# A change to a kernel

A Trainium2 kernel in raw Bass. Each change is traced through the code before it is run; then its result is given, and at the end why.

## The inputs

From the reference program:

~~~python
D_MODEL = 1024
BATCH = 1
SEQ = 128
DEPTH = 1
DEC_BATCH = 1
DEC_SEQ = 512
PAST_LEN = 128
GRID_W = 64
RW_HD = 64
RW_W = D_MODEL // 2
RW_HEADS = RW_W // RW_HD
RW_DECAY_LORA = 64
RW_AAA_LORA = 64
RW_GATE_LORA = 128
RW_DECAY_SCALE = 0.606531
RW_LN_EPS = 64e-5
GLA_HEADS = 4
GLA_V_W = D_MODEL - RW_W
GLA_QK_W = GLA_V_W // 2
GLA_DV = GLA_V_W // GLA_HEADS
GLA_DK = GLA_QK_W // GLA_HEADS
GLA_GK_LORA = 16
GLA_GATE_NORM = 16.0
GLA_CHUNK = 32
N_GROUPS = 4
EXPERTS_PER_GROUP = 4
N_EXPERTS = N_GROUPS * EXPERTS_PER_GROUP
D_EXPERT = 256
TOP_K_IN_GROUP = 2
N_MOD = 6
EPS = 1e-6
IN_SPLITS = (RW_W, RW_W, RW_W, RW_DECAY_LORA, RW_DECAY_LORA, RW_AAA_LORA, RW_AAA_LORA, RW_GATE_LORA,
             GLA_QK_W, GLA_QK_W, GLA_V_W, GLA_V_W, GLA_GK_LORA, GLA_GK_LORA)
D_IN = RW_W * 3 + RW_DECAY_LORA * 2 + RW_AAA_LORA * 2 + RW_GATE_LORA + GLA_QK_W * 2 + GLA_V_W * 2 + GLA_GK_LORA * 2
kernel_name = "bidir_rwkv7_gla_hier_moe_prefix_ctx"
~~~

The reference program's inputs, by name, type and shape:

~~~text
x_prompt: float32 [1, 128, 1024]
x_sample: float32 [1, 512, 1024]
state_rwkv: float32 [1, 1, 2, 8, 64, 64]
state_gla: float32 [1, 1, 2, 4, 64, 128]
c: float32 [1, 1024]
c_ctx: float32 [1024]
norm1_g: float32 [1, 1024]
norm2_g: float32 [1, 1024]
w_ada: float32 [1, 1024, 6144]
b_ada: float32 [1, 6144]
w_in: float32 [1, 1024, 3488]
w_out: float32 [1, 1024, 1024]
rw_conv: float32 [1, 3, 3, 1536]
rw_w0: float32 [1, 2, 512]
rw_w2: float32 [1, 2, 64, 512]
rw_a0: float32 [1, 2, 512]
rw_a2: float32 [1, 2, 64, 512]
rw_g2: float32 [1, 128, 512]
rw_k_k: float32 [1, 512]
rw_k_a: float32 [1, 512]
rw_r_k: float32 [1, 8, 64]
rw_ln_w: float32 [1, 512]
rw_ln_b: float32 [1, 512]
gla_gk2: float32 [1, 2, 16, 256]
gla_gk_b: float32 [1, 2, 256]
gla_norm_g: float32 [1, 128]
moe_w_group: float32 [1, 1024, 4]
moe_b_group: float32 [1, 4]
moe_w_expert: float32 [1, 1024, 16]
moe_b_expert: float32 [1, 16]
moe_w1: float32 [1, 16, 1024, 256]
moe_w3: float32 [1, 16, 1024, 256]
moe_w2: float32 [1, 16, 256, 1024]
final_g: float32 [1024]
~~~

## The kernel

This version passes the check below. Parts that the changes do not touch are left out, as marked.

~~~python
import concourse.bass as bass
from concourse import mybir
from contextlib import ExitStack
def trunk_program(nc, x_prompt, x_sample, state_rwkv, state_gla, c, c_ctx, norm1_g, norm2_g, w_ada, b_ada,
                  w_in, w_out, rw_conv, rw_w0, rw_w2, rw_a0, rw_a2, rw_g2, rw_k_k, rw_k_a, rw_r_k,
                  rw_ln_w, rw_ln_b, gla_gk2, gla_gk_b, gla_norm_g, moe_w_group, moe_b_group,
# ... lines 7 to 12 stand in the diff
    P = 128
    D = x_prompt.shape[2]
    KT = D // P
    CTX = x_prompt.shape[1]
    LAT = x_sample.shape[1]
    NT = (CTX + LAT) // P
    T = CTX + LAT
    GW = 64
    GH = LAT // GW
    RW = rw_ln_w.shape[1]
# ... lines 23 to 31 left out
    NMOD = w_ada.shape[2] // D
    NE = moe_w1.shape[1]
    NG = moe_w_group.shape[2]
    EPG = NE // NG
    F = moe_w1.shape[3]
    FT = F // P
    CH = 64
# ... lines 39 to 48 left out
    ctx = ExitStack()
    with ctx:
        def sb(name, n, parts=P):
            return ctx.enter_context(nc.sbuf_tensor(name, [parts, n], f32))
        def sem(name):
            return ctx.enter_context(nc.semaphore(name))
        SLAB = KT * 512
        RING = 2
# ... lines 57 to 62 left out
        rk_r = sb("rk_r", 2 * RC * T)
        kk_b = sb("kk_b", RC * T)
        vtok_b = sb("vtok_b", NT * RW)
        cl_b = sb("cl_b", 2 * RC * T)
# ... lines 67 to 72 left out
        maskA = sb("maskA", 2 * 3 * HD)
        w2_sb = sb("w2_sb", RW)
# ... lines 75 to 82 left out
        small = sb("small", 128)
        identh = sb("identh", HD)
        ring = region0[:, 0:RING * SLAB].rearrange("p (s k n) -> p s k n", s=RING, k=KT)
# ... lines 86 to 120 left out
        eps6 = small[:, 0:1]
# ... lines 122 to 125 left out
        rstd = small[:, 16:16 + NT]
# ... lines 127 to 155 left out
        for d, reg in enumerate((region0, region1)):
# ... lines 157 to 181 left out
            segs.append(g)
# ... lines 183 to 187 left out
        gbuf = region1[:, 0:6 * D].rearrange("p (v c n) -> p v c n", v=3, c=2)
        xt = region1[:, 6 * D:7 * D]
        ya = region1[:, 7 * D:7 * D + RW]
        rs8 = small[:, 116:124]
        ss1 = small[:, 28:29]
        grs20 = small[:, 84:84 + NT * GH_N]
        sqj = region1[:, 7 * D + RW:7 * D + 2 * RW]
        yT = region1[:, 8 * D:9 * D].rearrange("p (k t) -> p k t", k=KT)
        h2 = region1[:, 9 * D:10 * D]
        lnw = region0[:, RING * SLAB:RING * SLAB + RW]
        lnb = region0[:, RING * SLAB + RW:RING * SLAB + 2 * RW]
        g2_sb = region0[:, RING * SLAB + 2 * RW:RING * SLAB + 3 * RW]
        NR = NG + NE
# ... lines 201 to 211 stand in the diff
        ga2b = region1[:, 4 * D:6 * D].rearrange("p (c n) -> p c n", c=2)
        sg = region1[:, 6 * D:6 * D + 2 * F].rearrange("p (s f) -> p s f", s=2)
        ac = region1[:, 7 * D:7 * D + 2 * F].rearrange("p (s f) -> p s f", s=2)
        aT = region1[:, 8 * D:8 * D + 2 * F].rearrange("p (s f t) -> p s f t", s=2, f=FT)
        NB = 8
        PS = [ctx.enter_context(nc.psum_tensor(f"bank{i}", [P, 512], f32)) for i in range(NB)]
# ... lines 218 to 220 left out
        jobs = [("rows",)]
        for n in range(4):
            jobs += [("ada", n), ("adaT", n)]
        jobs += [("hl", k) for k in range(KT)] + [("hc", 0), ("hc", 1)]
        chan = ["q0", "q1", "g0", "g1"]
        tail = [f"r{i}" for i in range(RC)] + [f"k{i}" for i in range(RC)] + [f"v{i}" for i in range(RC)] + ["lw", "la", "lg"]
        for n in chan:
            jobs += [("pl", n), ("pc", n)]
        jobs += [("vg", t) for t in range(NT)] + [("og", t) for t in range(NT)]
        jobs += [("lgkl",), ("lgkc",)]
        jobs += [("gkl", d, i) for d in range(2) for i in range(GC)] + [("gkc",)]
        for n in tail:
            jobs += [("pl", n), ("pc", n)]
            if n == f"k{RC - 1}":
                jobs += [("kl", i) for i in range(RC)] + [("kc",), ("bonus",)]
            if n == f"v{RC - 1}":
                jobs += [("vt", t) for t in range(NT)]
        for p in range(NT):
            jobs += [("g1", p, d) for d in range(2)]
            for d in range(2):
                jobs += [("goA", p, d), ("gkv", p, d)]
            jobs += [("goB", p, 0), ("goB", p, 1)]
        for d in range(2):
            jobs += [("wl", d, i) for i in range(RC)] + [("wc", d)]
            jobs += [("al", d, i) for i in range(RC)] + [("ac", d)]
        for n in range(4, 2 * NMOD):
            jobs += [("ada", n), ("adaT", n)]
        SEG = ["tA", "tB", "tK"]
        INV = ["D2", "D2t", "D4", "X2", "D4t", "X3", "D8t", "X4", "X4t", "Z1", "X5", "X5t", "Z2", "X6"]
        for p in range(NT):
            if p == 1:
                jobs += [("s0",)]
            for d in range(2):
                jobs += [(n, p, d) for n in ("b0", "k0", "A", "b1", "k1", "tA", "tB", "tK", "AV")]
            for n in INV:
                jobs += [(n, p, d) for d in range(2)]
            for d in range(2):
                jobs += [("WU", p, d, 0), ("WU", p, d, 1)]
            for d in range(2):
                jobs += [("G", p, d, 0), ("G", p, d, 1), ("H", p, d, 0), ("H", p, d, 1)]
            jobs += [("seq", p, d, 0) for d in range(2)]
            jobs += [("seq", p, d, 1) for d in range(2)]
            for d in range(2):
                jobs += [("Ya", p, d), ("Yb", p, d)]
            if p == 0:
                jobs += [("st", 0), ("st", 1)]
        jobs += [("rowb", v, cnd, h) for v in ("ga1", "sc2", "sh2") for cnd in range(2) for h in range(2)]
        for t in range(NT):
# ... lines 269 to 281 stand in the diff
            return PS[J[key] % NB]
        def wait_filled(eng, *key):
            eng.wait_ge(filled, J[key] + 1)
        def wait_result(eng, *key):
            eng.wait_ge(drained[J[key] % NB], J[key] // NB + 1)
# ... lines 287 to 310 left out
        block = ctx.enter_context(nc.Block())
        def steps(eng, chain):
            count = {}
            def tell(ins, s):
                count[s.name] = count.get(s.name, 0) + 1
                ins.then_inc(s, 1)
                eng.wait_ge(s, count[s.name])
            def own(ins):
                tell(ins, chain)
            def out_of(ins, *key):
                ins.then_inc(drained[J[key] % NB], 1)
                eng.wait_ge(drained[J[key] % NB], J[key] // NB + 1)
            return own, tell, out_of
# ... lines 324 to 330 left out
        s_X1 = sem("inverse_start")
        MCUR = [0] + [(p - 1) % 2 for p in range(1, NT)]
        lgkT = kk_b[0:48, 0:T]
        def adarow(n):
            return region0[0:2, RING * SLAB + (n % 2) * 512:RING * SLAB + (n % 2) * 512 + 512]
# ... lines 336 to 342 stand in the diff
            v_ = a2_sb[:, at_:at_ + n_]
            if len(shp) == 2:
                v_ = v_.rearrange("p (t n) -> p t n", t=shp[0])
            if len(shp) == 3:
                v_ = v_.rearrange("p (t n m) -> p t n m", t=shp[0], n=shp[1])
            rt_v[nme] = v_
            at_ += n_
        LAST = {("ada", n): ("ada", n) for n in range(2 * NMOD)}
        LAST.update({"qk": ("pc", "g1"), "vg": ("vg", NT - 1), "og": ("og", NT - 1), "lgk": ("lgkc",), "r": ("pc", f"r{RC - 1}"),
# ... lines 352 to 376 left out
        s_wo = sem("late_loads")
        s_rwdone = sem("rwkv_done")
# ... lines 379 to 381 left out
        s_xt = sem("x_again")
        s_x1 = sem("x1_rows")
        s_x1r = sem("x1_rstd")
        s_h2 = sem("h2_rows")
        s_rg = sem("router_in")
        s_rex = sem("router_exps")
        s_sg = sem("gate_exps")
# ... lines 389 to 400 stand in the diff
            v = ap.unsqueeze(axis)
            shape = list(v.shape)
            shape[axis] = n
            return v.broadcast_to(shape)
# ... lines 405 to 407 left out
        def slab_dmas(sp, i):
            what = slabs[i]
            s = i % RING
            if isinstance(what, tuple):
                n = what[1]
                sp.dma_start(ring[:, s], w_ada_v[:, :, n * 512:(n + 1) * 512]).then_inc(slab_in[s], 16)
# ... lines 414 to 416 left out
            sp.dma_start(ring[:, s, :, 0:n], w_in_v[:, :, lo:lo + n]).then_inc(slab_in[s], 16)
        @block.sync
        def _(sp):
# ... lines 420 to 424 left out
            at = 0
            for src, n in rows1:
                sp.dma_start(region1[at:at + n, 0:P], src).then_inc(s_small, 16)
                at += n
            sp.dma_start(region1[0:NV2, P:2 * P], rw_conv[0].rearrange("i j (r c) -> (i j r) c", c=P)).then_inc(s_small, 16)
            sp.dma_start(region1[0:KT, 2 * P:3 * P], c_ctx.rearrange("(r c) -> r c", c=P)).then_inc(s_small, 16)
            sp.dma_start(region1[KT:2 * KT, 2 * P:3 * P], c[0].rearrange("(r c) -> r c", c=P)).then_inc(s_small, 16)
            sp.dma_start(w2_sb[:, :], rw_w2[0].rearrange("d k n -> (d k) n")).then_inc(s_small, 16)
            sp.dma_start(a2_sb[:, :], rw_a2[0].rearrange("d k n -> (d k) n")).then_inc(s_small, 16)
            sp.dma_start(gk2_sb[0:GKL, :], gla_gk2[0, 0]).then_inc(s_small, 16)
            sp.dma_start(gk2_sb[32:32 + GKL, :], gla_gk2[0, 1]).then_inc(s_small, 16)
            sp.dma_start(x_sb[:, 0], x_prompt[0]).then_inc(s_x, 16)
            for t in range(1, NT):
                sp.dma_start(x_sb[:, t], x_sample[0, (t - 1) * P:t * P, :]).then_inc(s_x, 16)
            for i in range(NS1):
                if i >= RING:
                    wait_filled(sp, *LAST[slabs[i - RING]])
                slab_dmas(sp, i)
            sp.wait_ge(s_gdone, 1)
            for d in range(2):
                sp.dma_start(s0buf[:, d].rearrange("v (h k) -> v h k", h=NH), state_rwkv[0, 0, d].rearrange("h v k -> v h k")).then_inc(s_rin, 16)
            sp.wait_ge(s_rwdone, 1)
            sp.dma_start(lnw, rw_ln_w[0].partition_broadcast(P)).then_inc(s_wo, 16)
            sp.dma_start(lnb, rw_ln_b[0].partition_broadcast(P)).then_inc(s_wo, 16)
            sp.dma_start(g2_sb, rw_g2[0]).then_inc(s_wo, 16)
            sp.dma_start(wr[:, :, 0:NG], moe_w_group[0].rearrange("(k p) n -> p k n", p=P)).then_inc(s_wo, 16)
            sp.dma_start(wr[:, :, NG:NR], moe_w_expert[0].rearrange("(k p) n -> p k n", p=P)).then_inc(s_wo, 16)
            sp.dma_start(br[:, 0:NG], moe_b_group[0].partition_broadcast(P)).then_inc(s_wo, 16)
            sp.dma_start(br[:, NG:NR], moe_b_expert[0].partition_broadcast(P)).then_inc(s_wo, 16)
# ... lines 454 to 473 stand in the diff
            sp.wait_ge(s_ydma, 16 * NT)
        @block.gpsimd
        def _(pool):
            own, tell, _o = steps(pool, s_pool)
            def select(ap, pattern, base, ch, op, fill=0.0):
                own(pool.affine_select(out=ap, in_=ap, compare_op=op, fill=fill, base=base, pattern=pattern, channel_multiplier=ch))
            own(pool.memset(ident[:, :], 0.0))
            select(ident[:, :], [[-1, P]], 0, 1, ALU.not_equal, 1.0)
# ... lines 482 to 486 left out
            own(pool.memset(maskA[:, :], 1.0))
            mk = mask[:, :].rearrange("p (d a i) -> p d a i", d=2, a=2)
            mD = maskD[:, :].rearrange("p (d a i) -> p d a i", d=2, a=2)
            mA = maskA[:, :].rearrange("p (d a i) -> p d a i", d=2, a=3)
            for half in (slice(0, HD), slice(HD, P)):
                select(mk[half, 0, 0], [[1, HD]], -1, -1, ALU.is_ge)
                select(mk[half, 0, 1], [[1, HD]], 0, -1, ALU.is_ge)
                select(mk[half, 1, 0], [[-1, HD]], -1, 1, ALU.is_ge)
                select(mk[half, 1, 1], [[-1, HD]], 0, 1, ALU.is_ge)
                for d in range(2):
                    for a, w in ((0, 16), (1, 32)):
                        v = mA[half, d, a].rearrange("p (n w) -> p n w", w=w)
                        select(v, [[-w, HD // w], [0, w]], 0, 1, ALU.is_ge)
                        select(v, [[w, HD // w], [0, w]], w - 1, -1, ALU.is_ge)
# ... lines 501 to 507 left out
            tell(pool.memset(small[:, 2:3], 1.0), s_const)
# ... lines 509 to 511 left out
            tell(pool.tensor_tensor(yg_b[:, :], yg_b[:, :], cl_b[:, RC * T:2 * RC * T], ALU.mult), s_sig)
# ... lines 513 to 523 left out
            for p in range(NT):
                for d in range(2):
                    g, t = segs[d], PAIRS[p][d]
                    tok = slice(t * P, (t + 1) * P)
                    pool.wait_ge(s_seg, 2 * p + d + 1)
# ... lines 529 to 534 stand in the diff
            def A(out, in_, func=ACT.Copy, **kw):
                return act.activation(out, in_, func, **kw)
            def copy_out(dst, key, src=None, scale=1.0):
                wait_filled(act, *key)
                src = bank(key)[:, :] if src is None else src
                out_of(A(dst, src, scale=scale), *key)
# ... lines 541 to 543 left out
            for t in range(NT):
                own(A(kk_b[:, 0:D], x_sb[:, t], ACT.Square, accum_out=ssum[:, t:t + 1]))
            own(A(rstd, ssum, ACT.Ln, scale=1.0 / D, bias=eps6))
            tell(A(rstd, rstd, ACT.Exp, scale=-0.5), s_xn)
            wait_result(act, "rows")
            tell(A(stmp, vec[:, vcond:vcond + 2 * KT], ACT.Exp, scale=-1.0), s_cond)
            act.wait_ge(s_g1, 1)
            for k in range(0, KT, 2):
                wait_filled(act, "hl", k)
                out_of(A(hT[:, k, P:T], bank(("hl", k))[:, :], ACT.Identity, scale=gscv[:, 0, k, 1:2], bias=modv[:, k, 1:2]), "hl", k)
            wait_filled(act, "hc", 0)
            for k in range(KT // 2):
                ins = A(hT[:, k, 0:P], bank(("hc", 0))[:, k * P:(k + 1) * P], ACT.Identity, scale=gscv[:, 0, k, 0:1], bias=modv[:, k, 0:1])
# ... lines 557 to 559 left out
            for n, i in (("q0", 0), ("q1", 1), ("g0", GC), ("g1", GC + 1)):
                sc = HD ** -0.5 if n[0] == "q" else 1.0
                copy_out(qk_g[:, i, P:T], ("pl", n), scale=sc)
                copy_out(qk_g[:, i, 0:P], ("pc", n), bank(("pc", n))[:, 0:P], scale=sc)
            for t in range(NT):
                copy_out(vg[:, t], ("vg", t))
            act.wait_ge(s_ogx, 1)
            sgm = cl_b[:, RC * T:2 * RC * T]
# ... lines 568 to 633 left out
            for p in range(NT):
# ... lines 635 to 658 left out
                for d in range(2):
                    t = PAIRS[p][d]
                    if first(p, d):
                        if p == 1:
                            act.wait_ge(s_rst, 32)
                        copy_out(yacc[:, t], ("Ya", p, d))
# ... lines 665 to 673 left out
            for v, nme in enumerate(("ga1", "sc2", "sh2")):
                for cnd in range(2):
                    for h in range(2):
                        copy_out(gbuf[:, v, cnd, h * 512:(h + 1) * 512], ("rowb", nme, cnd, h))
            for t in range(NT):
                act.wait_ge(s_y, t + 1)
                own(A(rs8, rs8, ACT.Ln, scale=1.0 / HD, bias=epsln))
                tell(A(rs8, rs8, ACT.Exp, scale=-0.5), s_yr)
                if t >= 1:
                    wait_filled(act, "out", t - 1, 1)
                for j in range(2):
                    copy_out(yT[:, 4 * j:4 * j + 4], ("yT", t, j), bank(("yT", t, j))[:, :].rearrange("p (k t) -> p k t", k=4))
                act.wait_ge(s_x1, t + 1)
                own(A(junk, x1[:, t], ACT.Square, accum_out=ss1))
                own(A(ss1, ss1, ACT.Ln, scale=1.0 / D, bias=eps6))
                tell(A(ss1, ss1, ACT.Exp, scale=-0.5), s_x1r)
                for j in range(2):
                    copy_out(h2T[:, 4 * j:4 * j + 4, t * P:(t + 1) * P], ("hT2", t, j), bank(("hT2", t, j))[:, :].rearrange("p (k t) -> p k t", k=4))
            act.wait_ge(s_rg, 1)
            tell(A(rt_v["ge"], rt_v["gd"], ACT.Exp), s_rex)
            act.wait_ge(s_rg, 2)
            tell(A(rt_v["E"], rt_v["E"], ACT.Exp), s_rex)
# ... lines 696 to 720 stand in the diff
            own, tell, out_of = steps(dve, s_dve)
            TT, TS, STT = dve.tensor_tensor, dve.tensor_scalar, dve.scalar_tensor_tensor
            mk = mask[:, :].rearrange("p (d a i) -> p d a i", d=2, a=2)
            mD = maskD[:, :].rearrange("p (d a i) -> p d a i", d=2, a=2)
            mA = maskA[:, :].rearrange("p (d a i) -> p d a i", d=2, a=3)
            def scan_masks(m):
                own(dve.memset(m, 1.0))
                for d in range(2):
                    at = 0 if d == 0 else CH - 1
                    own(dve.memset(m[:, d].rearrange("p (n i) -> p n i", i=CH)[:, :, at:at + 1], 0.0))
# ... lines 731 to 735 left out
            own(dve.memset(eps6, EPS))
# ... lines 737 to 741 left out
            own(TS(stmp, stmp, 1.0, None, ALU.add))
            own(dve.reciprocal(stmp, stmp))
            tell(TT(scond, stmp, vec[:, vcond:vcond + 2 * KT], ALU.mult), s_condt)
            own(TS(oneka, vec[:, vka:vka + RC], -1.0, 1.0, ALU.mult, ALU.add))
            own(TS(negka, vec[:, vka:vka + RC], -1.0, None, ALU.mult))
# ... lines 747 to 843 left out
            for p in range(NT):
                for d in range(2):
                    g, t = gws[d], PAIRS[p][d]
                    cs = gcl[:, d, :, t * P:(t + 1) * P].rearrange("p c (j i) -> p c j i", j=2)
                    at = CH - 1 if d == 0 else 0
# ... lines 849 to 851 left out
                for d in range(2):
                    g, t = gws[d], PAIRS[p][d]
                    b = bank(("g1", p, d))
                    wait_filled(dve, "g1", p, d)
                    own(TT(g.sT, b[:, 0:4 * HD].rearrange("p (h i) -> p h i", h=GH_N), bc(mk[:, d, 1], 1, GH_N), ALU.mult))
                    out_of(dve.tensor_copy(g.ktok, b[:, 4 * HD:8 * HD].rearrange("p (h i) -> p h i", h=GH_N)), "g1", p, d)
# ... lines 858 to 916 left out
            for p in range(NT):
# ... lines 918 to 922 left out
                for d in range(2):
# ... lines 924 to 935 left out
                    at = HD if d == 0 else 1
# ... lines 937 to 991 left out
            tell(dve.memset(small[:, 2:3], 1.0), s_rwdone)
            dve.wait_ge(s_wo, 160)
            mu8 = small[:, 104:112]
            for t in range(NT):
                cnd = 0 if t == 0 else 1
                y3 = yacc[:, t].rearrange("p (h i) -> p h i", h=NH)
                s3 = sqj.rearrange("p (h i) -> p h i", h=NH)
                own(dve.tensor_reduce(out=mu8, in_=y3, axis=AXX, op=ALU.add))
                own(TS(mu8, mu8, 1.0 / HD, None, ALU.mult))
                own(TT(y3, y3, bc(mu8, 2, HD), ALU.subtract))
                own(TT(s3, y3, y3, ALU.mult))
                tell(dve.tensor_reduce(out=rs8, in_=s3, axis=AXX, op=ALU.add), s_y)
                dve.wait_ge(s_yr, t + 1)
                own(TT(y3, y3, bc(rs8, 2, HD), ALU.mult))
                own(TT(yacc[:, t], yacc[:, t], lnw, ALU.mult))
                own(TT(yacc[:, t], yacc[:, t], lnb, ALU.add))
                own(TT(s3, vtok[:, t].rearrange("p (h i) -> p h i", h=NH), bc(bonus[:, t * NH:(t + 1) * NH], 2, HD), ALU.mult))
# ... lines 1009 to 1011 left out
                for h in range(2):
                    wait_filled(dve, "out", t, h)
                    if h == 0:
                        wait_result(dve, "rowb", "ga1", 1, 1)
                    out_of(TT(x1[:, t, h * 512:(h + 1) * 512], bank(("out", t, h))[:, :], gbuf[:, 0, cnd, h * 512:(h + 1) * 512], ALU.mult), "out", t, h)
                dve.wait_ge(s_xt, 16 * (t + 1))
                tell(TT(x1[:, t], x1[:, t], xt, ALU.add), s_x1)
                dve.wait_ge(s_x1r, t + 1)
# ... lines 1020 to 1025 stand in the diff
                out_of(TT(lgt[:, t], bank(("router", t))[:, 0:NR], br, ALU.add), "router", t)
            gl = lgt[:, :, 0:NG]
            el = lgt[:, :, NG:NR].rearrange("p t (g e) -> p t g e", g=NG)
            R = rt_v
            for j in range(NG):
                own(dve.memset(R["pref"][:, j:j + 1], float(NG - j)))
            def first_max(hot, val, mx):
                own(dve.tensor_reduce(out=mx, in_=val, axis=AXX, op=ALU.max))
                own(TT(hot, val, bc(mx, 2, NG), ALU.is_equal))
                own(TT(hot, hot, bc(R["pref"], 1, NT), ALU.mult))
                own(dve.tensor_reduce(out=R["m"], in_=hot, axis=AXX, op=ALU.max))
                own(TT(hot, hot, bc(R["m"], 2, NG), ALU.is_equal))
            first_max(R["hg"], gl, R["mg"])
            tell(TT(R["gd"], gl, bc(R["mg"], 2, NG), ALU.subtract), s_rg)
            own(TT(R["sel"], el.rearrange("p t g e -> p t e g"), bc(R["hg"], 2, EPG), ALU.mult))
            own(dve.tensor_reduce(out=R["es"], in_=R["sel"], axis=AXX, op=ALU.add))
            first_max(R["h1"], R["es"], R["m1"])
            own(STT(R["es"], R["h1"], -1e30, R["es"], ALU.mult, ALU.add))
            first_max(R["h2"], R["es"], R["m2"])
            tell(TT(R["E"], R["m2"], R["m1"], ALU.subtract), s_rg)
            dve.wait_ge(s_rex, 1)
            own(dve.tensor_reduce(out=R["m"], in_=R["ge"], axis=AXX, op=ALU.add))
            dve.wait_ge(s_rex, 2)
            own(TS(R["w1"], R["E"], 1.0, None, ALU.add))
# ... lines 1050 to 1063 stand in the diff
                    own(dve.reciprocal(sg[:, s], sg[:, s]))
# ... lines 1065 to 1085 stand in the diff
                return pe.matmul(out, lhsT, rhs, start=start, stop=stop)
            def tr(out, in_):
                n = in_.shape[0]
                return pe.transpose(out, in_, ident[0:n, 0:n])
            def open_bank(*key):
                n = J[key]
                assert n == done[0], (key, n, done[0])
                done[0] += 1
                if n >= NB:
                    pe.wait_ge(drained[n % NB], n // NB)
                return PS[n % NB]
# ... lines 1097 to 1102 left out
            def finish(ins):
                ins.then_inc(filled, 1)
# ... lines 1105 to 1108 left out
            def slab(what):
                i = slabs.index(what)
                pe.wait_ge(slab_in[i % RING], 16 * (i // RING + 1))
                return ring[:, i % RING]
# ... lines 1113 to 1115 left out
            tr(b[:, 0:NV1], region1[0:NV1, 0:P])
            tr(b[:, NV1:NV1 + NV2], region1[0:NV2, P:2 * P])
            finish(tr(b[:, vcond:vcond + 2 * KT], region1[0:2 * KT, 2 * P:3 * P]))
# ... lines 1119 to 1217 left out
            for p in range(NT):
# ... lines 1219 to 1233 left out
                for d in range(2):
                    g, t = gws[d], PAIRS[p][d]
                    wait_result(pe, "g1", p, d)
# ... lines 1237 to 1432 left out
            def row_vectors(nme):
                for cnd in range(2):
                    for h in range(2):
                        b = open_bank("rowb", nme, cnd, h)
                        for j in range(4):
                            k = 4 * h + j
                            col = {"ga1": modv[:, 2 * KT + k, cnd:cnd + 1], "sc2": gscv[:, 1, k, cnd:cnd + 1],
                                   "sh2": modv[:, 3 * KT + k, cnd:cnd + 1], "ga2": modv[:, 5 * KT + k, cnd:cnd + 1]}[nme]
                            ins = mm(b[:, j * P:(j + 1) * P], col.broadcast_to([P, P]), ident[:, :])
# ... lines 1442 to 1445 left out
            pe.wait_ge(s_wo, 160)
            for t in range(NT):
                finish(mm(open_bank("gate", t)[:, :], slg[:, t * P:(t + 1) * P], g2_sb))
                wait_result(pe, "gate", t)
                for j in range(2):
                    b = open_bank("yT", t, j)
                    src = ya if j == 0 else yg[:, t]
                    for i in range(4):
                        ins = tr(b[:, i * P:(i + 1) * P], src[:, i * P:(i + 1) * P])
# ... lines 1455 to 1457 left out
                for h in range(2):
                    b = open_bank("out", t, h)
                    for k in range(KT):
                        ins = mm(b[:, :], yT[:, k], ring[:, h, k, :], start=k == 0, stop=k == KT - 1)
                    finish(ins)
                pe.wait_ge(s_h2, t + 1)
                for j in range(2):
                    b = open_bank("hT2", t, j)
                    for i in range(4):
                        ins = tr(b[:, i * P:(i + 1) * P], h2[:, (4 * j + i) * P:(4 * j + i + 1) * P])
                    finish(ins)
                for j in range(2):
                    wait_result(pe, "hT2", t, j)
                b = open_bank("router", t)
                for k in range(KT):
# ... lines 1473 to 1501 stand in the diff
        "moe_w3", "moe_w2", "final_g"]
_OUTS = [((1, 128, 1024), "float32"), ((1, 512, 1024), "float32"), ((1, 1, 2, 8, 64, 64), "float32"), ((1, 1, 2, 4, 64, 128), "float32")]
def kernel(**inputs):
    import numpy as _np
# ... lines 1506 to 1510 left out
    for name in _INS:
        a = _np.ascontiguousarray(inputs[name])
        arrays[f"in_{name}_dram"] = a
        args.append(nc.dram_tensor(f"in_{name}_dram", a.shape, _mybir.dt.from_np(a.dtype), kind="ExternalInput").ap())
    for i, (shape, dtype) in enumerate(_OUTS):
        args.append(nc.dram_tensor(f"out_{i}_dram", shape, _mybir.dt.from_np(_np.dtype(dtype)), kind="ExternalOutput").ap())
# ... lines 1517 to 1519 left out
~~~

## The check

Each version is built for the chip and then run in the instruction-level simulator with its race detector on. The run must end, and the outputs must be finite and agree with the reference within bounds. A version can fail by a data race, a semaphore race, a deadlock, NaN or inf, wrong values, a read of memory that it has not written, or a refusal by the build. The simulator fills memory that was never written with NaN and refuses most reads of bytes that still belong to an earlier tile.

## Change 1, to the kernel above

~~~diff
--- before.py
+++ after.py
@@ -7,6 +7,8 @@
                   moe_w_expert, moe_b_expert, moe_w1, moe_w3, moe_w2, final_g,
                   y_prompt, y_sample, new_state_rwkv, new_state_gla):
     f32 = mybir.dt.float32
+    i32 = mybir.dt.int32
+    u32 = mybir.dt.uint32
     ALU = mybir.AluOpType
     ACT = mybir.ActivationFunctionType
     AXX = mybir.AxisListType.X
@@ -201,11 +203,28 @@
         wr = w2_sb[:, 0:KT * NR].rearrange("p (k n) -> p k n", k=KT)
         br = w2_sb[:, KT * NR:KT * NR + NR]
         lgt = w2_sb[:, 200:200 + NT * NR].rearrange("p (t n) -> p t n", t=NT)
-        cmb = w2_sb[:, 304:304 + NT * NE].rearrange("p (t g e) -> p t g e", t=NT, g=NG)
+        picked = w2_sb[:, 304:304 + NT * NE]
+        picked_v = picked.rearrange("p (t n) -> p t n", t=NT)
+        rtmp = w2_sb[:, 384:384 + NT * NE].rearrange("p (t n) -> p t n", t=NT)
+        slot0 = w2_sb[:, 464:464 + NE]
+        tokid = w2_sb[:, 480:480 + NT]
+        upper = maskA[:, 0:P]
+        ones = maskA[:, P:2 * P]
+        iota = maskA[:, 2 * P:3 * P]
+        onehot = vtok_b[:, 0:2 * NT * P].rearrange("p (j t s) -> p j t s", j=2, t=NT)
         rt = a2_sb[:, :]
         fg = kk_b[:, 0:D]
         junk = kk_b[:, D:2 * D]
         x1 = region3[:, :].rearrange("p (t n) -> p t n", t=NT)
+        xg = rk_r[:, 0:3 * D].rearrange("p (s n) -> p s n", s=3)
+        xgT = rk_r[:, 3 * D:5 * D].rearrange("p (s k t) -> p s k t", s=2, k=KT)
+        yg2 = rk_r[:, 0:4 * D].rearrange("p (s j n) -> p s j n", s=2, j=2)
+        yo = cl_b[:, 0:2 * D].rearrange("p (s n) -> p s n", s=2)
+        idx = ctx.enter_context(nc.sbuf_tensor("slot_tokens", [P, NE], u32))
+        pos = ctx.enter_context(nc.sbuf_tensor("pick_slots", [P, 2 * NT], u32))
+        most = ctx.enter_context(nc.sbuf_tensor("largest_count", [1, 1], i32))
+        h2_dram = nc.dram_tensor("h2_rows_dram", (T, D), f32, kind="Internal").ap()
+        ys_dram = nc.dram_tensor("expert_rows_dram", (NE * P, D), f32, kind="Internal").ap()
         h2T = rk_r[:, :].rearrange("p (k t) -> p k t", k=KT)
         acc = cl_b[:, :].rearrange("p (t n) -> p t n", t=NT)
         w2r = region1[:, 0:4 * D].rearrange("p (s f n) -> p s f n", s=2, f=FT)
@@ -269,13 +288,20 @@
             jobs += [("gate", t), ("yT", t, 0), ("yT", t, 1), ("out", t, 0), ("out", t, 1),
                      ("hT2", t, 0), ("hT2", t, 1), ("router", t)]
         jobs += [("rowb", "ga2", cnd, h) for cnd in range(2) for h in range(2)]
-        moe = []
-        for i in range(NE * NT):
-            moe.append(("ug", i))
-            if i > 0:
-                moe += [("aT", i - 1), ("dn", i - 1, 0), ("dn", i - 1, 1)]
-        moe += [("aT", NE * NT - 1), ("dn", NE * NT - 1, 0), ("dn", NE * NT - 1, 1)]
-        jobs += moe
+        jobs += [("rank",)]
+        for r in range(NT):
+            jobs += [("ids", r)]
+            for e in range(NE):
+                i = r * NE + e
+                if e == 0:
+                    jobs += [("xT", i, 0), ("xT", i, 1)]
+                jobs += [("ug", i)]
+                if e < NE - 1:
+                    jobs += [("xT", i + 1, 0), ("xT", i + 1, 1)]
+                if e > 0:
+                    jobs += [("dn", i - 1, 0), ("dn", i - 1, 1)]
+                jobs += [("aT", i)]
+            jobs += [("dn", i, 0), ("dn", i, 1)]
         J = {k: i for i, k in enumerate(jobs)}
         assert len(J) == len(jobs)
         def bank(key):
@@ -336,7 +362,8 @@
         rt_v, at_ = {}, 0
         for nme, shp in (("pref", (NG,)), ("hg", (NT, NG)), ("mg", (NT,)), ("gd", (NT, NG)), ("ge", (NT, NG)), ("sel", (NT, EPG, NG)),
                          ("es", (NT, EPG)), ("h1", (NT, EPG)), ("h2", (NT, EPG)), ("m", (NT,)), ("m1", (NT,)), ("m2", (NT,)),
-                         ("E", (NT,)), ("w1", (NT,)), ("w2", (NT,))):
+                         ("E", (NT,)), ("w1", (NT,)), ("w2", (NT,)), ("o1", (NT, NE)), ("o2", (NT, NE)), ("rk", (2 * NT,)),
+                         ("ps", (2 * NT,)), ("wt", (2 * NT,)), ("in", (2 * NT,)), ("ib", (2 * NT,)), ("wr", (2 * NT,)), ("mc", (1,))):
             n_ = 1
             for z in shp:
                 n_ *= z
@@ -389,12 +416,33 @@
         s_ac = sem("expert_acts")
         s_w13 = [sem(f"w13_in{i}") for i in range(2)]
         s_w2 = [sem(f"w2_in{i}") for i in range(2)]
-        s_fin = sem("final_rows")
+        s_h2d = sem("h2_stored")
+        s_tri = sem("routing_constants")
+        s_pick = sem("picks_ready")
+        s_most = sem("largest_count_ready")
+        s_oh = sem("slot_onehots")
+        s_idx = sem("slot_tokens_ready")
+        s_xg = [sem(f"gathered{i}") for i in range(3)]
+        s_ys = [sem(f"expert_rows_stored{i}") for i in range(2)]
+        s_moe = sem("experts_done")
+        s_yg = [sem(f"expert_rows_in{i}") for i in range(2)]
+        s_dve2 = sem("vector_last_steps")
+        s_act2 = sem("scalar_last_steps")
+        s_pos = sem("pick_slots_ready")
+        s_comb = sem("expert_rows_added")
+        s_fin = sem("x1_complete")
         s_finr = sem("final_rstd")
         s_yout = sem("y_out")
         s_ydma = sem("y_stored")
         def first(p, d):
             return d == 0 if p == 0 else p < NT - p
+        def rounds(eng, body):
+            body(0)
+            eng.wait_ge(s_most, 1)
+            n = eng.value_load(most[0:1, 0:1], min_val=0, max_val=T)
+            for r in range(1, NT):
+                with eng.If(n > r * P):
+                    body(r)
         def chunk(d, k):
             return k if d == 0 else 1 - k
         def bc(ap, axis, n):
@@ -454,20 +502,27 @@
             sp.dma_start(fg, final_g.partition_broadcast(P)).then_inc(s_wo, 16)
             for h in range(2):
                 sp.dma_start(ring[:, h], w_out_v[:, :, h * 512:(h + 1) * 512]).then_inc(s_wo, 16)
+            sp.dma_start(xt, x_prompt[0]).then_inc(s_xt, 16)
             for t in range(NT):
-                if t >= 1:
-                    sp.wait_ge(s_x1, t)
-                sp.dma_start(xt, x_prompt[0] if t == 0 else x_sample[0, (t - 1) * P:t * P, :]).then_inc(s_xt, 16)
-            for e in range(NE):
-                s = e % 2
-                if e < 2:
-                    wait_filled(sp, "router", NT - 1)
-                    sp.wait_ge(s_h2, NT)
-                else:
-                    wait_filled(sp, "dn", (e - 1) * NT - 1, 1)
-                sp.dma_start(ring[:, s, :, 0:F], moe_w1[0, e].rearrange("(k p) n -> p k n", p=P)).then_inc(s_w13[s], 16)
-                sp.dma_start(ring[:, s, :, F:2 * F], moe_w3[0, e].rearrange("(k p) n -> p k n", p=P)).then_inc(s_w13[s], 16)
-                sp.dma_start(w2r[:, s], moe_w2[0, e].rearrange("(f p) n -> p f n", p=P)).then_inc(s_w2[s], 16)
+                if t < NT - 1:
+                    sp.wait_ge(s_x1, t + 1)
+                    sp.dma_start(xt, x_sample[0, t * P:(t + 1) * P, :]).then_inc(s_xt, 16)
+                sp.wait_ge(s_h2, t + 1)
+                sp.dma_start(h2_dram[t * P:(t + 1) * P, :], h2).then_inc(s_h2d, 16)
+            def load_experts(r):
+                for e in range(NE):
+                    i = r * NE + e
+                    s = i % 2
+                    if i < 2:
+                        wait_filled(sp, "router", NT - 1)
+                    else:
+                        wait_filled(sp, "ug", i - 2)
+                    sp.dma_start(ring[:, s, :, 0:F], moe_w1[0, e].rearrange("(k p) n -> p k n", p=P)).then_inc(s_w13[s], 16)
+                    sp.dma_start(ring[:, s, :, F:2 * F], moe_w3[0, e].rearrange("(k p) n -> p k n", p=P)).then_inc(s_w13[s], 16)
+                    if i >= 2:
+                        wait_filled(sp, "dn", i - 2, 1)
+                    sp.dma_start(w2r[:, s], moe_w2[0, e].rearrange("(f p) n -> p f n", p=P)).then_inc(s_w2[s], 16)
+            rounds(sp, load_experts)
             for t in range(NT):
                 sp.wait_ge(s_yout, t + 1)
                 sp.dma_start(y_prompt[0] if t == 0 else y_sample[0, (t - 1) * P:t * P, :], acc[:, t]).then_inc(s_ydma, 16)
@@ -529,6 +584,36 @@
                     tell(pool.tensor_tensor(g.t1, kkT[:, :, tok], aa[:, d, :, tok], ALU.mult), s_t1)
                     pool.wait_ge(s_f, 2 * p + d + 1)
                     tell(pool.tensor_tensor(g.t2, g.t2, kT[:, :, tok], ALU.mult), s_t1)
+            pool.wait_ge(s_rwdone, 1)
+            pool.wait_ge(s_wo, 160)
+            own(pool.memset(upper, 1.0))
+            select(upper, [[1, P]], -1, -1, ALU.is_ge)
+            own(pool.memset(ones, 1.0))
+            own(pool.iota(iota, [[1, P]], base=0, channel_multiplier=0, allow_small_or_imprecise_dtypes=True))
+            own(pool.iota(slot0, [[P, NE]], base=0, channel_multiplier=0, allow_small_or_imprecise_dtypes=True))
+            tell(pool.iota(tokid, [[P, NT]], base=0, channel_multiplier=1, allow_small_or_imprecise_dtypes=True), s_tri)
+            def gather_rows(r):
+                if r == 0:
+                    pool.wait_ge(s_h2d, 16 * NT)
+                else:
+                    pool.wait_ge(s_comb, NT * r)
+                pool.wait_ge(s_idx, r + 1)
+                for e in range(NE):
+                    i = r * NE + e
+                    if i >= 3:
+                        wait_filled(pool, "xT", i - 3, 1)
+                    pool.indirect_dma_start(out=xg[:, i % 3], out_offset=None, in_=h2_dram,
+                                            in_offset=bass.IndirectOffsetOnAxis(ap=idx[:, e:e + 1], axis=0)).then_inc(s_xg[i % 3], 16)
+                pool.wait_ge(s_moe, r + 1)
+                pool.wait_ge(s_pos, r + 1)
+                for t in range(NT):
+                    n = r * NT + t
+                    if t >= 2:
+                        pool.wait_ge(s_comb, n - 1)
+                    for j in range(2):
+                        pool.indirect_dma_start(out=yg2[:, t % 2, j], out_offset=None, in_=ys_dram,
+                                                in_offset=bass.IndirectOffsetOnAxis(ap=pos[:, j * NT + t:j * NT + t + 1], axis=0)).then_inc(s_yg[t % 2], 16)
+            rounds(pool, gather_rows)
         @block.scalar
         def _(act):
             own, tell, out_of = steps(act, s_act)
@@ -696,25 +781,41 @@
             for cnd in range(2):
                 for h in range(2):
                     copy_out(ga2b[:, cnd, h * 512:(h + 1) * 512], ("rowb", "ga2", cnd, h))
-            for i in range(NE * NT + 1):
-                if i < NE * NT:
+            def expert_copies(r):
+                def expert_rows(i):
+                    if i >= 2:
+                        act.wait_ge(s_ys[i % 2], 16 * (i // 2))
+                    for h in range(2):
+                        copy_out(yo[:, i % 2, h * 512:(h + 1) * 512], ("dn", i, h))
+                    at = (i % NE) * P
+                    act.dma_start(ys_dram[at:at + P, :], yo[:, i % 2]).then_inc(s_ys[i % 2], 16)
+                for e in range(NE):
+                    i = r * NE + e
+                    if e == 0:
+                        for j in range(2):
+                            copy_out(xgT[:, i % 2, 4 * j:4 * j + 4], ("xT", i, j), bank(("xT", i, j))[:, :].rearrange("p (k t) -> p k t", k=4))
                     wait_filled(act, "ug", i)
                     if i >= 2:
                         wait_result(act, "ug", i - 2)
                     tell(A(sg[:, i % 2], bank(("ug", i))[:, F:2 * F], ACT.Exp, scale=-1.0), s_sg)
-                if i >= 1:
-                    j = i - 1
-                    if j >= 2:
-                        wait_filled(act, "dn", j - 2, 1)
-                    copy_out(aT[:, j % 2], ("aT", j), bank(("aT", j))[:, 0:FT * P].rearrange("p (f t) -> p f t", f=FT))
-                    if j < NT:
-                        for h in range(2):
-                            copy_out(acc[:, j, h * 512:(h + 1) * 512], ("dn", j, h))
+                    if e < NE - 1:
+                        for j in range(2):
+                            copy_out(xgT[:, (i + 1) % 2, 4 * j:4 * j + 4], ("xT", i + 1, j),
+                                     bank(("xT", i + 1, j))[:, :].rearrange("p (k t) -> p k t", k=4))
+                    if e > 0:
+                        expert_rows(i - 1)
+                    copy_out(aT[:, i % 2], ("aT", i), bank(("aT", i))[:, 0:FT * P].rearrange("p (f t) -> p f t", f=FT))
+                expert_rows(i)
+                for s in range(2):
+                    act.wait_ge(s_ys[s], 8 * (i + 1))
+                tell(A(small[:, 3:4], ss1), s_moe)
+            rounds(act, expert_copies)
+            own, tell, out_of = steps(act, s_act2)
+            act.wait_ge(s_fin, 1)
             for t in range(NT):
-                act.wait_ge(s_fin, t + 1)
-                own(A(junk, x1[:, t], ACT.Square, accum_out=ss1))
-                own(A(ss1, ss1, ACT.Ln, scale=1.0 / D, bias=eps6))
-                tell(A(ss1, ss1, ACT.Exp, scale=-0.5), s_finr)
+                own(A(junk, x1[:, t], ACT.Square, accum_out=rstd[:, t:t + 1]))
+                own(A(rstd[:, t:t + 1], rstd[:, t:t + 1], ACT.Ln, scale=1.0 / D, bias=eps6))
+                tell(A(rstd[:, t:t + 1], rstd[:, t:t + 1], ACT.Exp, scale=-0.5), s_finr)
             act.wait_ge(s_rst, 32)
         @block.vector
         def _(dve):
@@ -1020,6 +1121,7 @@
                 wait_result(dve, "rowb", "sh2", 1, 1)
                 if t >= 1:
                     wait_filled(dve, "hT2", t - 1, 1)
+                    dve.wait_ge(s_h2d, 16 * t)
                 own(STT(h2, x1[:, t], ss1, gbuf[:, 1, cnd], ALU.mult, ALU.mult))
                 tell(TT(h2, h2, gbuf[:, 2, cnd], ALU.add), s_h2)
                 wait_filled(dve, "router", t)
@@ -1050,14 +1152,46 @@
             own(TT(R["w1"], R["w1"], R["m"], ALU.mult))
             own(dve.reciprocal(R["w1"], R["w1"]))
             own(TT(R["w2"], R["w1"], R["E"], ALU.mult))
-            own(TT(R["h1"], R["h1"], bc(R["w1"], 2, EPG), ALU.mult))
-            own(TT(R["h2"], R["h2"], bc(R["w2"], 2, EPG), ALU.mult))
-            own(TT(R["h1"], R["h1"], R["h2"], ALU.add))
-            for g_ in range(NG):
-                own(TT(cmb[:, :, g_], R["h1"], bc(R["hg"][:, :, g_], 2, EPG), ALU.mult))
-            for i in range(NE * NT + 1):
-                if i < NE * NT:
-                    e, t, s = i // NT, i % NT, i % 2
+            dve.wait_ge(s_tri, 1)
+            for o_, h_ in (("o1", "h1"), ("o2", "h2")):
+                v = R[o_].rearrange("p t (g e) -> p t g e", g=NG)
+                for g_ in range(NG):
+                    own(TT(v[:, :, g_], R[h_], bc(R["hg"][:, :, g_], 2, EPG), ALU.mult))
+            tell(TT(picked_v, R["o1"], R["o2"], ALU.add), s_pick)
+            wait_filled(dve, "rank")
+            own(dve.tensor_reduce(out=R["mc"], in_=bank(("rank",))[:, NT * NE:(NT + 1) * NE], axis=AXX, op=ALU.max))
+            tell(dve.tensor_copy(most[0:1, 0:1], R["mc"][0:1, :]), s_most)
+            rank = bank(("rank",))[:, 0:NT * NE].rearrange("p (t n) -> p t n", t=NT)
+            for j, o_ in enumerate(("o1", "o2")):
+                js = slice(j * NT, (j + 1) * NT)
+                ins = TT(rtmp, rank, R[o_], ALU.mult)
+                own(ins) if j == 0 else out_of(ins, "rank")
+                own(dve.tensor_reduce(out=R["rk"][:, js], in_=rtmp, axis=AXX, op=ALU.add))
+                own(TT(rtmp, R[o_], bc(slot0, 1, NT), ALU.mult))
+                own(dve.tensor_reduce(out=R["ps"][:, js], in_=rtmp, axis=AXX, op=ALU.add))
+                own(dve.tensor_copy(R["wt"][:, js], R["w1" if j == 0 else "w2"]))
+                own(TT(R[o_], R[o_], bc(tokid, 2, NE), ALU.mult))
+            own(TT(R["ps"], R["ps"], R["rk"], ALU.add))
+            def expert_gates(r):
+                if r >= 1:
+                    for s in range(3):
+                        dve.wait_ge(s_xg[s], 16 * len(range(s, r * NE, 3)))
+                for j in range(2):
+                    for t in range(NT):
+                        ins = TS(onehot[:, j, t], iota, float(r * P), R["rk"][:, j * NT + t:j * NT + t + 1], ALU.add, ALU.is_equal)
+                        own(ins) if (j, t) != (1, NT - 1) else tell(ins, s_oh)
+                wait_filled(dve, "ids", r)
+                out_of(dve.tensor_copy(idx[:, :], bank(("ids", r))[:, 0:NE]), "ids", r)
+                tell(dve.memset(small[:, 2:3], 1.0), s_idx)
+                own(TS(R["in"], R["rk"], float(r * P), None, ALU.is_ge))
+                own(TS(R["ib"], R["rk"], float((r + 1) * P), None, ALU.is_lt))
+                own(TT(R["in"], R["in"], R["ib"], ALU.mult))
+                own(STT(R["ib"], R["ps"], float(-r * P), R["in"], ALU.add, ALU.mult))
+                own(TT(R["wr"], R["wt"], R["in"], ALU.mult))
+                tell(dve.tensor_copy(pos[:, :], R["ib"]), s_pos)
+                for e in range(NE):
+                    i = r * NE + e
+                    s = i % 2
                     v = bank(("ug", i))
                     dve.wait_ge(s_sg, i + 1)
                     own(TS(sg[:, s], sg[:, s], 1.0, None, ALU.add))
@@ -1065,21 +1199,22 @@
                     own(TT(sg[:, s], sg[:, s], v[:, F:2 * F], ALU.mult))
                     if i >= 2:
                         wait_filled(dve, "aT", i - 2)
-                    out_of(STT(ac[:, s], v[:, 0:F], cmb[:, t, e // EPG, e % EPG:e % EPG + 1], sg[:, s], ALU.mult, ALU.mult), "ug", i)
-                if i >= 1 + NT:
-                    j = i - 1
-                    for h in range(2):
-                        wait_filled(dve, "dn", j, h)
-                        a = acc[:, j % NT, h * 512:(h + 1) * 512]
-                        out_of(TT(a, bank(("dn", j, h))[:, :], a, ALU.add), "dn", j, h)
+                    out_of(TT(ac[:, s], v[:, 0:F], sg[:, s], ALU.mult), "ug", i)
+                for t in range(NT):
+                    cnd = 0 if t == 0 else 1
+                    g0, g1 = yg2[:, t % 2, 0], yg2[:, t % 2, 1]
+                    uses = r * len(range(t % 2, NT, 2)) + t // 2 + 1
+                    dve.wait_ge(s_yg[t % 2], 32 * uses)
+                    own(TS(g0, g0, R["wr"][:, t:t + 1], None, ALU.mult))
+                    own(STT(g0, g1, R["wr"][:, NT + t:NT + t + 1], g0, ALU.mult, ALU.add))
+                    own(TT(g0, g0, ga2b[:, cnd], ALU.mult))
+                    tell(TT(x1[:, t], x1[:, t], g0, ALU.add), s_comb)
+            rounds(dve, expert_gates)
+            own, tell, out_of = steps(dve, s_dve2)
+            tell(dve.memset(small[:, 3:4], 1.0), s_fin)
             for t in range(NT):
-                cnd = 0 if t == 0 else 1
-                if t == 0:
-                    wait_result(dve, "rowb", "ga2", 1, 1)
-                own(TT(acc[:, t], acc[:, t], ga2b[:, cnd], ALU.mult))
-                tell(TT(x1[:, t], x1[:, t], acc[:, t], ALU.add), s_fin)
                 dve.wait_ge(s_finr, t + 1)
-                tell(STT(acc[:, t], x1[:, t], ss1, fg, ALU.mult, ALU.mult), s_yout)
+                tell(STT(acc[:, t], x1[:, t], rstd[:, t:t + 1], fg, ALU.mult, ALU.mult), s_yout)
         @block.tensor
         def _(pe):
             def mm(out, lhsT, rhs, start=True, stop=True):
@@ -1473,29 +1608,57 @@
                     ins = mm(b[:, 0:NR], h2T[:, k, t * P:(t + 1) * P], wr[:, k, :], start=k == 0, stop=k == KT - 1)
                 finish(ins)
             row_vectors("ga2")
-            for i in range(NE * NT + 1):
-                if i < NE * NT:
-                    e, t = i // NT, i % NT
-                    if t == 0:
-                        pe.wait_ge(s_w13[e % 2], 32 * (e // 2 + 1))
-                        pe.wait_ge(s_w2[e % 2], 16 * (e // 2 + 1))
+            pe.wait_ge(s_pick, 1)
+            b = open_bank("rank")
+            for t in range(NT + 1):
+                o = b[:, t * NE:(t + 1) * NE]
+                for u in range(min(t + 1, NT)):
+                    ins = mm(o, upper if u == t else ones, picked[:, u * NE:(u + 1) * NE], start=u == 0, stop=u == min(t, NT - 1))
+            finish(ins)
+            def expert_products(r):
+                pe.wait_ge(s_oh, r + 1)
+                b = open_bank("ids", r)
+                for j in range(2):
+                    for t in range(NT):
+                        ins = mm(b[:, 0:NE], onehot[:, j, t], rt_v["o1" if j == 0 else "o2"][:, t], start=(j, t) == (0, 0), stop=(j, t) == (1, NT - 1))
+                finish(ins)
+                def turn_rows(i):
+                    pe.wait_ge(s_xg[i % 3], 16 * (i // 3 + 1))
+                    for j in range(2):
+                        b = open_bank("xT", i, j)
+                        for k in range(4):
+                            ins = tr(b[:, k * P:(k + 1) * P], xg[:, i % 3, (4 * j + k) * P:(4 * j + k + 1) * P])
+                        finish(ins)
+                def down(i):
+                    wait_result(pe, "aT", i)
+                    pe.wait_ge(s_w2[i % 2], 16 * (i // 2 + 1))
+                    for h in range(2):
+                        b = open_bank("dn", i, h)
+                        for f in range(FT):
+                            ins = mm(b[:, :], aT[:, i % 2, f], w2r[:, i % 2, f, h * 512:(h + 1) * 512], start=f == 0, stop=f == FT - 1)
+                        finish(ins)
+                for e in range(NE):
+                    i = r * NE + e
+                    if e == 0:
+                        turn_rows(i)
+                    for j in range(2):
+                        wait_result(pe, "xT", i, j)
+                    pe.wait_ge(s_w13[i % 2], 32 * (i // 2 + 1))
                     b = open_bank("ug", i)
                     for k in range(KT):
-                        ins = mm(b[:, :], h2T[:, k, t * P:(t + 1) * P], ring[:, e % 2, k, :], start=k == 0, stop=k == KT - 1)
+                        ins = mm(b[:, :], xgT[:, i % 2, k], ring[:, i % 2, k, :], start=k == 0, stop=k == KT - 1)
                     finish(ins)
-                if i >= 1:
-                    j, e = i - 1, (i - 1) // NT
-                    wait_result(pe, "ug", j)
-                    b = open_bank("aT", j)
+                    if e < NE - 1:
+                        turn_rows(i + 1)
+                    if e > 0:
+                        down(i - 1)
+                    wait_result(pe, "ug", i)
+                    b = open_bank("aT", i)
                     for f in range(FT):
-                        ins = tr(b[:, f * P:(f + 1) * P], ac[:, j % 2, f * P:(f + 1) * P])
+                        ins = tr(b[:, f * P:(f + 1) * P], ac[:, i % 2, f * P:(f + 1) * P])
                     finish(ins)
-                    wait_result(pe, "aT", j)
-                    for h in range(2):
-                        b = open_bank("dn", j, h)
-                        for f in range(FT):
-                            ins = mm(b[:, :], aT[:, j % 2, f], w2r[:, e % 2, f, h * 512:(h + 1) * 512], start=f == 0, stop=f == FT - 1)
-                        finish(ins)
+                down(i)
+            rounds(pe, expert_products)
 _INS = ["x_prompt", "x_sample", "state_rwkv", "state_gla", "c", "c_ctx", "norm1_g", "norm2_g", "w_ada", "b_ada", "w_in",
         "w_out", "rw_conv", "rw_w0", "rw_w2", "rw_a0", "rw_a2", "rw_g2", "rw_k_k", "rw_k_a", "rw_r_k", "rw_ln_w", "rw_ln_b",
         "gla_gk2", "gla_gk_b", "gla_norm_g", "moe_w_group", "moe_b_group", "moe_w_expert", "moe_b_expert", "moe_w1",
~~~

### Trace

1. Hunks in order.
 - Dtypes i32 and u32.
 - New views: `picked`, `rtmp`, `slot0`, `tokid` in w2_sb; `upper`, `ones`, `iota` in maskA; `onehot` in vtok_b; `xg`, `xgT`, `yg2` in rk_r; `yo` in cl_b. New tensors: idx, pos, most, and two DRAM tensors.
 - - Job list: rank once, then ids, xT, ug, dn, aT per round.
 - Router scratch names in a2_sb.
 - Semaphores and `rounds`.
 - SP: h2 stores, and weight loads by round.
 - Pool: constants and gathers.
 - ACT: copies, stores of yo, final norm.
 - DVE: h2 guard, ranks, gates, combine, final scale.
 - PE: rank, ids, transposes, products.

2. Space inside the views. RW=512, NT=5, NE=16, NR=20, T=640. In w2_sb: wr is 0:160, br 160:180, lgt 200:300, picked 304:384, rtmp 384:464, slot0 464:480, tokid 480:485; all below 512 and disjoint. In a2_sb the old names sum to 239; o1 and o2 add 160, six names of 10 add 60, mc adds 1, giving 460. maskA has 384 columns, three of 128. onehot takes 1280 of 2560. rk_r has 5120 = 5D: xg 0:3D, xgT 3D:5D, yg2 0:4D. The new SBUF tensors add about a hundred bytes per partition.

3. Do Pool's constants hit live data? Pool waits `s_rwdone` and `s_wo` ≥ 160. SP's s_wo DMAs are lnw, lnb, g2, wr twice, br twice, fg and two ring loads: ten, so 160. DVE tells s_rwdone after its recurrence work. Some readers of maskA stand in left-out lines, but the printed signal marks the end of that phase. Each Pool write is owned before the next; `s_tri` is told last, and DVE waits for it before reading tokid or slot0. PE reaches `upper` through s_pick, which follows s_tri.

4. h2 path. SP preloads xt for t=0. At t=0 it waits s_x1 ≥ 1, loads x_sample rows 0:128, waits s_h2 ≥ 1 and stores h2. DVE at t=1 waits s_x1r, then `dve.wait_ge(s_h2d, 16 * t)` = 16 before rewriting h2. At t=4 no xt load follows, and the store makes s_h2d 80. One DMA is in flight per semaphore, so no foreign increment fills a wait. SP has passed s_h2 ≥ 5 before loading w2r over the ga1 and sc2 rows, which replaces the removed explicit wait.

5. Rank arithmetic. `select(upper, [[1, P]], -1, -1, is_ge)` keeps m-p-1 ≥ 0, strict, so the product is an exclusive count. Group t=0 uses upper on u=0; t=2 uses ones, ones, upper; t=5 uses five ones, giving totals. Six groups share one bank: could a later start spoil an earlier group? The Trainium skill's PSUM page says first_mm clears bits and not data over the bank, and each group here finishes before the next opens. Finished sums stay.

6. Slot lists. o1 and o2 are one-hot, as h1, h2 and hg are unscaled now. rk is the rank of the pick, ps = 128e + rk. o is then scaled by tokid, after picked, rk and ps were read, each owned. onehot compares iota + 128r with rk. ids[s,e] sums to the token number, at most 639, and 0 for an empty slot. Empty slots gather row 0 of h2_dram, written and finite. Conversion to u32 goes through tensor_copy from PSUM to SBUF, legal for VectorE.

7. PE order against the jobs. Round 0: ids; e=0: xT0, ug0, xT1, aT0; e=1: ug1, xT2, dn0, aT1; e=15: ug15, dn14, aT15; then dn15. The list has the same order, so `assert n == done[0]` holds. ACT follows: xT0, exp 0, xT1, aT0, exp 1, xT2, dn0, aT1. DVE drains ug. Opening ug i needs the job eight back, dn i-3 half 1, which ACT drained before its aT i-2 copy. No cycle appears.

8. Buffer reuse in that loop. xgT slot (i+1)%2 is rewritten after ACT saw filled ug i, so ug i-1 had finished. aT[i%2] is rewritten after filled dn i-1. sg is rewritten after the ug i-2 drain. ac waits filled aT i-2. ring slot i waits ug i-2; w2r waits dn i-2,1. PE waits s_w13 at 32 and s_w2 at 16 per use; slot 0's second load follows the first wait. xg slot i%3 waits xT i-3,1, whose transposes followed s_xg.

9. First gather writes over h2T, which router matmuls read. s_idx follows s_pick, after every router bank was drained, so those matmuls had completed.

10. Stores of yo. i=2 waits s_ys[0] ≥ 16; at the end i=15 gives 8·16=128, exactly eight stores per parity. copy_out waits for its own result before act.dma_start. s_moe comes after all stores, and Pool gathers ys_dram after s_moe and s_pos. This is completion by full count, as the Trainium skill's DMA page requires.

11. Combine. yg2 overlaps xg and xgT; s_moe follows dn15, so every transpose and ug had finished. Two gathers put 32 on s_yg; DVE waits for 32. t=2 refills slot 0 after s_comb ≥ 1; t=4 after s_comb ≥ 3. uses for t=4 is 3: 96. The removed wait on ga2b: does anything still order it? ACT's ga2b copies complete before its first s_sg, and DVE waits s_sg before combining. Closed there.

12. Rounds beyond 0. With totals above 128, r=1 runs on all five engines from the same `most`. Skipped rounds are a tail, so static counts stay right inside. DVE rewrites idx after s_xg counts 6, 5, 5 uses: 96, 80, 80. Pool waits s_comb ≥ 5 before writing xg over yg2. Picks outside a round get position 0 and weight 0, over finite ys_dram rows. pos was consumed before DVE's s_yg waits passed.

13. After the branches, counts could differ from trace time. DVE and ACT take fresh `steps` on s_dve2 and s_act2; s_fin, s_finr and s_yout start at zero. SP uses s_yout and s_ydma only. acc overwrites yo after s_moe reached DVE through Pool and s_yg. rstd columns 16:21 replace the shared ss1, so ACT may run ahead safely.

14. small[:,3:4] is written by ACT and later by DVE; its earlier owner, if any, stands in left-out lines. Printed later reads use eps6 and rstd only. value_load and If on each engine rest on the builder, which the printed code cannot settle.

15. Weighing: no fault was met. The riskiest access is the yg2 gather over xg/xgT, closed by `pool.wait_ge(s_moe, r + 1)`. The residual doubt is the runtime branch and the left-out column owners. The forecast is a pass.

Verdict before the run: it passes the check (chance of passing: 82 in 100).

### Result

The version passed the check.

## Why change 1 passed

A near version failed with a semaphore race:

~~~text
SemaphoreRace: Activation (I-2362) waits for semaphore $189 expert_rows_stored >= 16, which can be met by Activation (I-2327) (incremented it to 16) and also by Activation (I-2347) (incremented it to 32): on hardware the wait may pass after either.
~~~

From that version to this one (the hunks that bear on the fault; 7 others are left out):

~~~diff
--- before.py
+++ after.py
@@ -424,10 +424,12 @@
         s_idx = sem("slot_tokens_ready")
         s_xg = [sem(f"gathered{i}") for i in range(3)]
-        s_ys = sem("expert_rows_stored")
+        s_ys = [sem(f"expert_rows_stored{i}") for i in range(2)]
         s_moe = sem("experts_done")
         s_yg = [sem(f"expert_rows_in{i}") for i in range(2)]
         s_dve2 = sem("vector_last_steps")
         s_act2 = sem("scalar_last_steps")
-        s_fin = sem("final_rows")
+        s_pos = sem("pick_slots_ready")
+        s_comb = sem("expert_rows_added")
+        s_fin = sem("x1_complete")
         s_finr = sem("final_rstd")
         s_yout = sem("y_out")
@@ -779,9 +785,9 @@
                 def expert_rows(i):
                     if i >= 2:
-                        act.wait_ge(s_ys, 16 * (i - 1))
+                        act.wait_ge(s_ys[i % 2], 16 * (i // 2))
                     for h in range(2):
                         copy_out(yo[:, i % 2, h * 512:(h + 1) * 512], ("dn", i, h))
-                    at = (i % NE) * T + r * P
-                    act.dma_start(ys_dram[at:at + P, :], yo[:, i % 2]).then_inc(s_ys, 16)
+                    at = (i % NE) * P
+                    act.dma_start(ys_dram[at:at + P, :], yo[:, i % 2]).then_inc(s_ys[i % 2], 16)
                 for e in range(NE):
                     i = r * NE + e
@@ -801,13 +807,14 @@
                     copy_out(aT[:, i % 2], ("aT", i), bank(("aT", i))[:, 0:FT * P].rearrange("p (f t) -> p f t", f=FT))
                 expert_rows(i)
-                act.wait_ge(s_ys, 16 * (i + 1))
+                for s in range(2):
+                    act.wait_ge(s_ys[s], 8 * (i + 1))
+                tell(A(small[:, 3:4], ss1), s_moe)
             rounds(act, expert_copies)
             own, tell, out_of = steps(act, s_act2)
-            tell(A(ss1, ss1), s_moe)
+            act.wait_ge(s_fin, 1)
             for t in range(NT):
-                act.wait_ge(s_fin, t + 1)
-                own(A(junk, x1[:, t], ACT.Square, accum_out=ss1))
-                own(A(ss1, ss1, ACT.Ln, scale=1.0 / D, bias=eps6))
-                tell(A(ss1, ss1, ACT.Exp, scale=-0.5), s_finr)
+                own(A(junk, x1[:, t], ACT.Square, accum_out=rstd[:, t:t + 1]))
+                own(A(rstd[:, t:t + 1], rstd[:, t:t + 1], ACT.Ln, scale=1.0 / D, bias=eps6))
+                tell(A(rstd[:, t:t + 1], rstd[:, t:t + 1], ACT.Exp, scale=-0.5), s_finr)
             act.wait_ge(s_rst, 32)
         @block.vector
~~~

The easiest place to break is the store of expert rows, where two DMAs from `yo` are in flight together. In the near version both raised one `s_ys`. `act.wait_ge(s_ys, 16 * (i - 1))` at i=2 asks for 16 after stores 0 and 1 were issued. Either can supply it, so `yo[:, 0]` could be overwritten while store 0 still reads it. The message says this: `expert_rows_stored >= 16` can be met by I-2327 or by I-2347. Which store each id is follows likely from the order.

The passing version has one semaphore per slot: `.then_inc(s_ys[i % 2], 16)` and `act.wait_ge(s_ys[i % 2], 16 * (i // 2))`. At i=2 only store 0 has raised `s_ys[0]`; at i=4 stores 0 and 2 have, and store 2 was issued after the wait for store 0. So each value has one source. The closing loop waits for 8·16 = 128 on each slot in round 0. The Trainium skill's DMA page advises the cure used here: one semaphore per in-flight slot, not one per stream.

The other rewritten lines shown raise `s_moe` in each round instead of once after the rounds, store every round's rows at the same place in `ys_dram`, wait for `s_fin` once and give each token tile its own `rstd` column; the message does not bear on them.

On a chip. No chip run of this version is shown, and a pass in the simulator leaves that open.

The trace in hindsight. The forecast was right. Step 10 decided it, with correct counts (16 at i=2, 128 per parity), but it credits "completion by full count" and does not say that the split by parity leaves one store in flight per semaphore, which is the point of the near failure. Step 9's "every router bank was drained" holds, since `lgt` is complete before the picks. Step 11's 96 for t=4 is right: slot 0 serves t=0, 2, 4. Step 12's 6, 5, 5 uses give 96, 80, 80. Steps 3 and 14 rested partly on left-out lines. The result settles their doubts for the checked inputs; whether those inputs enter a later round is not printed, so step 12's rounds stay open if none does.

To carry over. When a change stores from two alternating buffers by DMA, check that each store which a wait does not count is ordered after the wait or after the stores that it counts: where a wait counts only the older of two stores in flight and nothing orders the two, give each buffer its own semaphore and count its uses.
